# A change to a kernel

A Trainium2 kernel in raw Bass. Each change is traced through the code before it is run; then its result is given, and at the end why.

## The inputs

From the reference program:

~~~python
D_MODEL = 1024
BATCH = 1
SEQ = 512
DEPTH = 2
N_A = DEPTH // 2
N_B = DEPTH - N_A
PLE_DIM = 256
N_HEADS = 16
HEAD_DIM = 64
ROPE_DIM = 32
QK_DIM = HEAD_DIM + ROPE_DIM
Q_LORA = 384
KV_LORA = 256
MIX_WIDTH = N_HEADS * HEAD_DIM
MLA_IN = Q_LORA + KV_LORA + ROPE_DIM + MIX_WIDTH
SB_IN = 2 * MIX_WIDTH
ROPE_THETA = 10000.0
Q_BLOCK = 128
EPS = 1e-6
N_A_LAYERS = DEPTH // 2
N_B_LAYERS = DEPTH - N_A_LAYERS
CHUNK = 128
A_EXPAND = 2
A_WIDTH = A_EXPAND * D_MODEL
A_GROUPS = 16
A_GROUP_DIM = A_WIDTH // A_GROUPS
N_Q_HEADS = D_MODEL // HEAD_DIM
N_KV_HEADS = max(1, N_Q_HEADS // 8)
Q_PER_KV = N_Q_HEADS // N_KV_HEADS
B_WIDTH = N_Q_HEADS * HEAD_DIM
KV_WIDTH = N_KV_HEADS * HEAD_DIM
WINDOW = 128
EPS_2 = 1e-5
_drawn_inputs = setup_inputs
def setup_inputs(seed=0):
    out = dict(first_inputs(seed))
    for name, value in second_inputs(seed + 1).items():
        if name != "x":
            out[name + "_2"] = value
    return out
def setup_inputs(seed=0):
    import zlib
    import numpy as np
    out = dict(_drawn_inputs(seed))
    spreads = {}
    factors = {'mla_ln_g': 8.0,
     'mla_q_norm_g': 8.0,
     'mla_kv_norm_g': 8.0,
     'mla_q_head_g': 8.0,
     'mla_k_head_g': 8.0,
     'kv_ln_g': 8.0,
     'sb_ln_g': 8.0,
     'a_norm_g_2': 8.0,
     'a_ln_g_2': 31.36,
     'a_ln_b_2': 28.855,
     'a_bs_2': 8.0,
     'kv_norm_g_2': 23.258,
     'b_kv_2': 19.404,
     'b_norm_g_2': 21.512,
     'b_bq_2': 8.0,
     'b_sinks_2': 182.264,
     'final_norm_g_2': 20.359}
    for name, (base, spread) in spreads.items():
        noise = np.random.default_rng([zlib.crc32(name.encode()), seed]).standard_normal(out[name].shape)
        drawn = base * np.exp(spread * noise) if base else spread * noise
        out[name] = __import__('jax').numpy.asarray(drawn.astype(out[name].dtype))
    for name, factor in factors.items():
        out[name] = (out[name] * factor).astype(out[name].dtype)
    return out
~~~

## The kernel

This version passes the check below. Parts that the changes do not touch are left out, as marked.

~~~python
import numpy as np
from contextlib import ExitStack
import concourse.bass as bass
from concourse import mybir
F32 = mybir.dt.float32
F32R = mybir.dt.float32r
I32 = mybir.dt.int32
ALU = mybir.AluOpType
ACT = mybir.ActivationFunctionType
AX = mybir.AxisListType
P = 128
T = 512
MB = T // P
D = 1024
KD = D // P
HEADS = 16
PAIRS = HEADS // 2
# ... lines 18 to 23 left out
GROUPS = 16
# ... lines 25 to 33 left out
def constants():
# ... lines 35 to 54 left out
    at, cols = 0, {}
    for name, a in parts.items():
        cols[name] = (at, at + a.shape[1])
# ... lines 58 to 61 left out
        self.name, self.w, self.kt, self.groups, self.token_major = name, w, kt, groups, token_major
        self.acts, self.items = acts, items
        self.n = len(groups)
        self.lpg = (kt + 1) // 2
class Chain:
    def __init__(self, eng, sem):
        self.eng, self.sem, self.n, self.off = eng, sem, 0, 0
    def mark(self, ins):
        ins.then_inc(self.sem, 1)
        self.n += 1
        return self.n
    def wait(self, n):
        self.eng.wait_ge(self.sem, n + self.off)
# ... lines 75 to 85 left out
def build(nc, ctx, ins, out, cols):
    sems = {}
    def S(name):
        if name not in sems:
            sems[name] = ctx.enter_context(nc.semaphore(name))
        return sems[name]
# ... lines 92 to 102 left out
    w_hi = [keep(f"w_hi{s}", [P, 2, T], F32R) for s in range(2)]
    w_lo = [keep(f"w_lo{s}", [P, 2, T], F32R) for s in range(2)]
# ... lines 105 to 107 left out
    SGM = at[0]
    sgm = [keep(f"sgm{s}", [P, T]) for s in range(2)]
    sq = [keep(f"sq{s}", [P, T]) for s in range(2)]
    acc = keep("acc", [P, T])
# ... lines 112 to 114 left out
    ident, keep_t, inv_mla = (cst[:, slice(*cols[n])] for n in ("ident", "keep_t", "inv_mla"))
    ident_r = keep("ident_r", [P, P], F32R)
    neg_tri_r = keep("neg_tri_r", [P, P], F32R)
    neg_one_r = keep("neg_one_r", [P, P], F32R)
    causal_r = keep("causal_r", [P, P], F32R)
    strict_r = keep("strict_r", [P, P], F32R)
    window_r = keep("window_r", [P, 2 * P], F32R)
    ones = keep("ones", [P, P])
# ... lines 123 to 130 left out
    def put(name, shape, kb, dt=F32, of=None):
        off = (R2 if of is None else of) + int(kb * 1024)
        assert of is not None or off + int(np.prod(shape[1:])) * 4 <= nc.sbuf_usable_end, name
        return nc.alloc_sbuf_tensor_at(name, shape, dt, offset=off)
    ps = [nc.alloc_psum_tensor(f"ps{b}", [P, T], F32) for b in range(8)]
# ... lines 136 to 142 stand in the diff
    cqh, cql = put("cqh", [P, 5, T], 0, F32R), put("cql", [P, 5, T], 10, F32R)
    q_tok = put("q_tok", [P, MB, HEADS * QK], 20)
    kv_tok = put("kv_tok", [P, MB, HEADS, 2 * HD], 44)
# ... lines 146 to 169 left out
    v_g = put("v_g", [P, GROUPS, MB, P], 0)
    ug = put("ug", [P, GROUPS, T], 32)
    wsT = put("wsT", [P, GROUPS, P], 64)
    ws_tok = put("ws_tok", [P, GROUPS, P], 72)
    bs_all = put("bs_all", [P, GROUPS, P], 72)
    v_ring = [put(f"v_ring{s}", [P, MB, P], 80 + 2 * s) for s in range(2)] + [put(f"v_ring{2 + s}", [P, MB, P], 2 * s, of=SGM) for s in range(2)]
# ... lines 176 to 220 left out
    first_item, n_items = {}, 0
    for name, n in (("h_mla", 8), ("latent", 5), ("o_mla", 8), ("p0", 2), ("x0", 8), ("h_kv", 8), ("h_sb", 8), ("o_sb", 8),
                    ("p1", 2), ("x1", 8), ("h_g", 8), ("y", 16), ("h_bq", 8), ("h_bkv", 8), ("o_b", 8)):
        first_item[name] = n_items
# ... lines 225 to 263 left out
    lin, loads, n_groups = {}, [], 0
# ... lines 265 to 268 left out
    for L in LINEARS:
        lin[L.name] = L
        L.load0, L.group0 = len(loads), n_groups
        L.read, L.read0 = read_by.get(L.name, (L.name + "_read", 0))
# ... lines 273 to 278 left out
    def result_bank(m, half):
        return ps[4 * ((lin["b_out"].group0 + half) % 2) + m]
# ... lines 281 to 298 left out
    def _(sp_):
        sp_.dma_start(cst[:, :], ins["consts"][:, 0:ncst]).then_inc(S("cst_in"), 16)
        for m in range(MB):
            sp_.dma_start(x_tok[:, m, :], ins["x"][0, m * P:(m + 1) * P, :]).then_inc(S(f"x_in{m}"), 16)
        def load(r, i=None):
# ... lines 304 to 306 left out
            if r >= 4:
                sp_.wait_ge(S("lo_ready"), turn + (r - 3))
            src = src[:, :, c0:c0 + w] if i is None else src[:, :, bass.ds(i * (2 * T) + c0, w)]
            sp_.dma_start(stage[r % 4][:, 0:nk, 0:w], src).then_inc(loaded[r % 4], 16)
        for L in LINEARS:
            if L.name in LOOPED:
                with sp_.Fori(0, L.n // 2) as i:
                    for r in range(L.load0, L.load0 + 2 * L.lpg):
                        load(r, i)
# ... lines 316 to 321 stand in the diff
                sp_.dma_start(out[0, m * P:(m + 1) * P, h * T:(h + 1) * T], out_tok[:, m, h * T:(h + 1) * T]).then_inc(S("stored"), 16)
        sp_.wait_ge(S("stored"), 16 * 8)
    @block.tensor
    def _(pe):
        def three(bank, wh, wl, mh, ml, start, stop):
            pe.matmul(bank, wh, mh, start=start, stop=False)
            pe.matmul(bank, wh, ml, start=False, stop=False)
            return pe.matmul(bank, wl, mh, start=False, stop=stop)
        def group(L, g, i=None, before={}):
            G = L.group0 + g
            for l, last in ((0, "o_read"), (1, "o2_read")):
                if G == lin[f"out{l}"].group0 + 1:
                    pe.wait_ge(S(last), HEADS)
# ... lines 335 to 346 stand in the diff
                    pe.wait_ge(S("lo_ready"), (r + 1) + (0 if i is None else 2 * L.lpg * i))
# ... lines 348 to 363 stand in the diff
            if name in LOOPED:
                with pe.Fori(0, L.n // 2) as i:
                    for g in range(2):
                        group(L, g, i)
            else:
                for g in range(L.n):
                    group(L, g, before=late if g == L.n - 1 else {} if g else before if r is None else norm(r, L.group0))
        norm_bank = {lin[name].group0 + 1: r + 1 for r, name in enumerate(("mla_cq", "sh_k", "g_v", "b_q"))}
        def token_sums(r, bank, c):
            pe.wait_ge(S("acc_done"), 7 * (r + 1))
            for m in range(MB):
                t = pe.matmul(bank[:, c + m:c + m + 1], acc[:, m * P:(m + 1) * P], ones[:, 0:1], start=True, stop=True)
            t.then_inc(S("norm_done"), 1)
        def norm(r, G):
            bank = ps[4 * ((G + 1) % 2) + 3]
            def sums():
                if r:
                    pe.wait_ge(S(group_read[G - 1][0]), group_read[G - 1][1])
                token_sums(r, bank, 0)
            def spread():
                pe.wait_ge(S("diag_ok"), r + 1)
                pe.matmul(bank[:, :], ones[:, :], sq[0][:, :], start=True, stop=True).then_inc(S("rstd_done"), 1)
            return {6: sums, 7: spread}
        pe.wait_ge(S("cst_in"), 16)
        pe.wait_ge(S("rows_in"), 16)
# ... lines 389 to 402 stand in the diff
        def latents(first, last):
            def do():
                G = lin["q_up"].group0
                pe.wait_ge(S(group_read[G - 2][0]), group_read[G - 2][1])
                for k in range(first, last):
# ... lines 408 to 416 left out
        def to_T(s, ring, sem, bank=7):
            for m in range(MB):
                t = pe.transpose(ps[bank][0:QK, m * P:(m + 1) * P], ring[s][:, m, :], ident)
            t.then_inc(S(sem), 1)
# ... lines 421 to 438 left out
        def mla_probs_T(h, first):
            if not first:
                pe.wait_ge(S("pT_a"), h)
# ... lines 442 to 449 left out
        def mla_values(h, pair, first):
            pe.wait_ge(S("pT_a"), h + 1)
            pe.wait_ge(S("pT_b"), h + 1)
            pe.wait_ge(S("v_ok"), pair + 1)
            if not first:
                pe.wait_ge(S("o_read"), h)
            for j in range(MB):
                t = pe.matmul(ps[6][:, j * P:T], v_pair[:, j, :], prT[:, KEY_COL[j]:KEY_COL[j] + T - j * P],
                              start=j == 0, stop=j == MB - 1, skip_group_check=True)
            t.then_inc(S("o_done"), 1)
        def mla_pair(i, first=False, last=False):
            a, b = 2 * i, 2 * i + 1
            mla_scores(a, 0, first)
            if first:
                pe.wait_ge(S(group_read[G + 3][0]), group_read[G + 3][1])
# ... lines 465 to 476 left out
        G = lin["kv_up"].group0
        assert G % 2 == 0
        def first_head():
            pe.wait_ge(S(group_read[G + 2][0]), group_read[G + 2][1])
            pe.wait_ge(S("masks_ok"), 5)
# ... lines 482 to 485 left out
        mla_pair(0, first=True)
# ... lines 487 to 493 stand in the diff
                pe.wait_ge(S("p_in"), 16 * (l + 1))
                for k in range(2):
                    for m in range(MB):
                        t = pe.transpose(ps[4 + k][:, m * P:(m + 1) * P], p_tok[:, m, k * P:(k + 1) * P], ident)
                    t.then_inc(S("p_T"), 1)
            def spatial_weights():
                pe.wait_ge(S("o2_read"), HEADS)
                pe.wait_ge(S("src_ready"), source(first_item["p1"] + 1))
                pe.wait_ge(S("ws_in"), 16)
                for g in range(GROUPS):
# ... lines 504 to 510 stand in the diff
        linear("sh_k", 1)
# ... lines 512 to 554 left out
        G = lin["sb_q"].group0
        assert G % 2 == 0
        def first_scores():
            pe.wait_ge(S(group_read[G][0]), group_read[G][1])
# ... lines 559 to 576 left out
        for s in range(2):
            sb_step(HEADS - 2 + s, s, PAIRS - 1, scores=False)
        sb_values(HEADS - 1, 1, PAIRS - 1)
        linear("out1", before=on_the_way(1))
        linear("proj1")
        linear("gate1")
# ... lines 583 to 599 stand in the diff
        linear("b_kv")
        G = lin["b_gate"].group0
        assert G % 2 == 1
        def keys_and_q():
            pe.wait_ge(S(group_read[G][0]), group_read[G][1])
# ... lines 605 to 633 left out
        def win_values(h, s, e, first=False):
            pe.wait_ge(S("pwT_ok"), h + 1)
            if not first:
                pe.wait_ge(S("ow_read"), h)
            for j in range(MB):
                n = min(256, T - j * P)
                t = pe.matmul(ps[W_OUT][:, j * P:j * P + n], v_dup[:, e, j, :], pwT[s][:, j, 0:n],
                              start=j == 0, stop=j == MB - 1, skip_group_check=True)
            t.then_inc(S("ow_done"), 1)
        def win_q(i, bank=W_Q):
# ... lines 644 to 649 left out
        def win_pair(i, before, e, after):
            a, b = 2 * i, 2 * i + 1
            if before is not None:
                pe.wait_ge(S("wexp_done"), a)
            win_scores(b, 1, e)
            if before is None:
                pe.wait_ge(S(group_read[G + 1][0]), group_read[G + 1][1])
# ... lines 657 to 662 left out
            if after is not None:
                pe.wait_ge(S("bqT_ok"), i + 2)
                pe.wait_ge(S("wexp_done"), a + 1)
# ... lines 666 to 673 left out
        win_pair(3, 0, 0, 1)
        win_pair(4, 0, 1, 1)
# ... lines 676 to 691 stand in the diff
            t.then_inc(S("fin_T"), 1)
    @block.scalar
    def _(act):
        link = Chain(act, S("act_chain"))
        ahead = [0]
        def split_to(r, i=None):
            while ahead[0] <= r:
                split(ahead[0], i)
                ahead[0] += 1
        def split(r, i=None):
# ... lines 702 to 708 left out
            act.activation(w_hi[r % 2][:, 0:nk, 0:w], stage[r % 4][:, 0:nk, 0:w], ACT.Copy).then_inc(S("hi_ready"), 1)
        def hi(s):
# ... lines 711 to 715 left out
            else:
                act.wait_ge(S("src_ready"), source(s))
                act.activation(h, src, ACT.Copy).then_inc(S("act_hi"), 1)
        def used(name):
            act.wait_ge(S("ring_used"), end_load(name))
        def group_done(L, g, i=None):
            act.wait_ge(S("ring_used"), L.load0 + (g + 1) * L.lpg + (0 if i is None else i * 2 * L.lpg))
        def linear(name, read=None, extra=(), first=None, further=False, near=False):
# ... lines 724 to 730 stand in the diff
                for g in range(count):
                    for j in range(L.lpg):
                        split_to(L.load0 + g * L.lpg + j + 1, i)
                        if g and j < 2:
                            reads(g - 1, range(4) if L.lpg == 1 else range(2 * j, 2 * j + 2), i)
                        if extra:
                            extra.pop(0)()
                end = L.load0 + count * L.lpg
                split_to(end + (0 if near else 1), i)
                if first:
                    first()
                reads(count - 1, range(2), i)
                if further:
# ... lines 744 to 750 stand in the diff
                    groups(2, i)
                ahead[0] = end_load(name) + n
            else:
                groups(L.n)
            assert not extra
        def square(r, k):
            act.wait_ge(S("x_new"), 8 * r + k + 1)
            if k >= 2 or r:
                act.wait_ge(S("acc_done"), 7 * r + (max(1, k - 2) if k >= 2 else 0))
            act.activation(sq[k % 2][:, :], xT[:, k, :], ACT.Square).then_inc(S("sq_done"), 1)
# ... lines 761 to 766 left out
        def copy_to(t):
            def read(L, g, n, bank):
                act.activation(chunk(t, 4 * g + n), bank[:, :], ACT.Copy).then_inc(S(L.read), 1)
            return read
        def normed_rows(t, r):
            def read(L, g, n, bank):
                if g == 0 and n == 0:
                    act.wait_ge(S("nrm_ok"), r + 1)
                act.activation(t[:, n, g * T:(g + 1) * T], bank[:, :], ACT.Identity, scale=nrm[:, n:n + 1]).then_inc(S(L.read), 1)
# ... lines 776 to 801 stand in the diff
                for (a, b), to in (((0, Q_LORA), lat_ss[:, m:m + 1]), ((Q_LORA, Q_LORA + KV_LORA), lat_ss[:, MB + m:MB + m + 1]),
                                   ((Q_LORA + KV_LORA, 672), kr_ss[:, m, :])):
                    last = act.activation(lat_sq[:, m, a:b], proj[:, m, a:b], ACT.Square, accum_out=to)
            last.then_inc(S("lat_sq"), 1)
# ... lines 806 to 831 left out
        def head_T(h, s, sem, to, g, ok, bank=7):
            act.wait_ge(S(sem), h + 1)
# ... lines 834 to 852 left out
        def probs_T(h, first=False):
# ... lines 854 to 856 left out
            act.activation(prT[:, 0:T], ps[3][:, :], ACT.Copy).then_inc(S("pT_a"), 1)
        def o_hi(pair, buf, sem, name):
            act.wait_ge(S(sem), 2 * pair + 2)
            act.activation(chunk(buf, pair), tmp[0][:, :], ACT.Copy).then_inc(S("act_hi"), 1)
        def mla_pair(i, first=False, last=False):
# ... lines 862 to 874 left out
            probs(b, 1, between=None if last else lambda: head_T(a + 2, 0, "qT_done", qT, "q", "qT_ok"))
            if not last:
                head_T(a + 2, 0, "kT_done", kT, "k", "kT_ok")
            probs_T(b)
        mla_pair(0, first=True)
# ... lines 880 to 885 stand in the diff
                hi(s)
        def x_hi(l):
            def read(L, g, n, bank):
                hi(first_item[f"x{l}"] + 4 * g + n)
            return read
        def sigmoid(l, r, after):
# ... lines 892 to 915 left out
        def soft(h, s, first=False):
# ... lines 917 to 927 left out
            for p, (_, a, b) in enumerate(PIECES):
                link.wait(done[p])
                act.activation(sp[s][:, a:b], sp[s][:, a:b], ACT.Ln, bias=1.0).then_inc(S("soft_done"), 1)
# ... lines 931 to 937 left out
        def sb_values(i, first=False):
# ... lines 939 to 941 left out
            act.activation(v_pair2[:, :, :], vs, ACT.Copy).then_inc(S("v2_ok"), 1)
# ... lines 943 to 967 left out
        def v_read(L, g, n, bank):
# ... lines 969 to 972 left out
        def g_silu(L, g, n, bank):
# ... lines 974 to 976 left out
                act.wait_ge(S(L.read), 4 * g + (L.read0 + m + 1))
                act.activation(sgm[m % 2][:, :], sgm[m % 2][:, :], ACT.Silu).then_inc(S("gs_ready"), 1)
            for m in (n - 1, n):
# ... lines 980 to 986 stand in the diff
                g = 4 * i + s
                act.wait_ge(S("sv_free"), g + 1)
                act.activation(v_ring[s][:, :, :], v_g[:, bass.ds(g, 1), :, :], ACT.Copy).then_inc(S("vr_ok"), 1)
        linear("g_g", g_silu, further=True)
        def x_square(r, after=None):
# ... lines 992 to 1002 left out
        def win_q(i, first=False, bank=W_Q):
# ... lines 1004 to 1006 left out
            act.activation(bqT[:, :], ps[bank][:, :], ACT.Copy, scale=HD ** -0.5).then_inc(S("bqT_ok"), 1)
        def win_probs(h, s):
# ... lines 1009 to 1016 left out
            act.activation(es_w[s], es_w[s], ACT.Exp).then_inc(S("wexp_done"), 1)
        def win_probs_T(h, s):
# ... lines 1019 to 1023 left out
            act.activation(flat[:, T:T + 384], ps[W_PROBS + 1][:, 0:384], ACT.Copy).then_inc(S("pwT_ok"), 1)
# ... lines 1025 to 1035 left out
        def keys_and_q():
            for e in range(2):
                act.wait_ge(S("k2_T"), e + 1)
                act.activation(k2T[:, e, :], ps[W_SCORES[1] + e][:, :], ACT.Copy).then_inc(S("k2_ok"), 1)
# ... lines 1040 to 1043 left out
        linear("b_gate", first_silu, [nothing] * 6 + [keys_and_q, lambda: win_probs(0, 0)], near=True)
# ... lines 1045 to 1047 left out
        for n in range(4):
            silu_gate(lin["b_gate"], 1, n, None)
# ... lines 1050 to 1055 stand in the diff
        for h in range(2):
            act.wait_ge(S("fin_T"), 4 * h + 4)
            for m in range(2):
                act.activation(out_tok[:, m, h * T:(h + 1) * T], result_bank(m, h)[:, :], ACT.Identity, scale=nrm[:, m:m + 1])\
                   .then_inc(S("out_act"), 1)
    @block.vector
    def _(dve):
        link = Chain(dve, S("dve_chain"))
        ahead = [0]
        def split_to(r, i=None):
            while ahead[0] <= r:
                split(ahead[0], i)
                ahead[0] += 1
# ... lines 1069 to 1075 left out
        def lo(s):
            dve.wait_ge(S("act_hi"), s + 1)
            src, h, l = parts(s)
            name, k = item(s)
            if name in ROUND:
                dve.scalar_tensor_tensor(l, xT[:, k, :], gain(name, k), h, ALU.mult, ALU.subtract).then_inc(S("act_lo"), 1)
            else:
                dve.tensor_tensor(l, src, h, ALU.subtract).then_inc(S("act_lo"), 1)
        def tmp_free(name, k):
            if first_item[name] + k >= 2:
                dve.wait_ge(S("act_lo"), first_item[name] + max(k - 1, 0))
        def group_done(L, g, i=None):
            dve.wait_ge(S("ring_used"), L.load0 + (g + 1) * L.lpg + (0 if i is None else i * 2 * L.lpg))
        def linear(name, read=None, extra=(), then=None, first=None, further=False, near=False):
# ... lines 1090 to 1096 stand in the diff
                        if then and n % 2:
                            then(at, n - 1)
            def groups(count, i=None):
                for g in range(count):
                    for j in range(L.lpg):
                        split_to(L.load0 + g * L.lpg + j + 1, i)
                        if g and j < 2:
                            reads(g - 1, range(4) if L.lpg == 1 else range(2 * j, 2 * j + 2), i)
                        if extra:
                            extra.pop(0)()
                end = L.load0 + count * L.lpg
                split_to(end + (0 if near else 1), i)
                if first:
                    first()
                reads(count - 1, range(2), i)
                if further:
# ... lines 1113 to 1119 stand in the diff
                    groups(2, i)
                ahead[0] = end_load(name) + n
            else:
                groups(L.n)
            assert not extra
        def chunk(t, k):
            return t[:, k, :] if isinstance(k, int) else t[:, bass.ds(k, 1), :]
        def add_square(r, k):
            if k == 0:
                return
            dve.wait_ge(S("sq_done"), 8 * r + k + 1)
            if k > 1:
                dve.wait_ge(S("acc_done"), 7 * r + k - 1)
            dve.tensor_tensor(acc[:, :], sq[0][:, :] if k == 1 else acc[:, :], sq[k % 2][:, :], ALU.add).then_inc(S("acc_done"), 1)
        def mean_square(r, eps, sums):
            dve.wait_ge(S("norm_done"), r + 1)
            dve.tensor_scalar(nrm, sums, 1.0 / D, eps, ALU.mult, ALU.add).then_inc(S("nrm_in"), 1)
            dve.wait_ge(S("nrm_ok"), r + 1)
        def norm(r, eps, name):
            def do():
                bank = ps[4 * ((lin[name].group0 + 1) % 2) + 3]
                mean_square(r, eps, bank[:, 0:MB])
                for m in range(MB):
                    t = dve.tensor_scalar(sq[0][:, m * P:(m + 1) * P], ident, nrm[:, m:m + 1], None, ALU.mult)
                t.then_inc(S("diag_ok"), 1)
                dve.wait_ge(S("rstd_done"), r + 1)
                dve.tensor_copy(rstd[:, :], bank[:, :]).then_inc(S("rstd_ok"), 1)
            return do
        def nothing():
            pass
        def normed_to(t, r, scale=None):
            def read(L, g, n, bank):
                dve.wait_ge(S("rstd_ok"), r + 1)
                k = 4 * g + n
                to = t[n % 2][:, :] if isinstance(t, list) else chunk(t, k)
                if isinstance(t, list):
                    dve.wait_ge(S("sgm_free"), k + 1)
                if scale is None:
                    ins = dve.tensor_tensor(to, bank[:, :], rstd[:, :], ALU.mult)
                else:
                    ins = dve.scalar_tensor_tensor(to, bank[:, :], scale, rstd[:, :], ALU.mult, ALU.mult)
                ins.then_inc(S(L.read), 1)
            return read
        def stream(name, a, b, make):
# ... lines 1164 to 1167 left out
            lo(first_item[name] + b - 1)
        dve.memset(minus_half, -0.5).then_inc(S("half_set"), 1)
        dve.memset(ones[:, :], 1.0).then_inc(S("ones_ok"), 1)
        dve.memset(neg_one_r[:, :].bitcast(F32), -1.0).then_inc(S("ones_ok"), 1)
        dve.wait_ge(S("pos_in"), 16)
        dve.tensor_copy(pos_f[:, :], pos_i[:, :]).then_inc(S("pos_f"), 1)
# ... lines 1174 to 1187 stand in the diff
            for m in range(MB):
                t = dve.tensor_scalar(ang[:, m, :], inv_mla, pos[:, m:m + 1], None, ALU.mult)
            link(t)
            magic = 1.5 * 2.0 ** 23
            link(dve.tensor_scalar(turns, ang, 1.0 / (2.0 * np.pi), magic, ALU.mult, ALU.add))
            link(dve.tensor_scalar(turns, turns, -magic, None, ALU.add))
# ... lines 1194 to 1200 left out
            dve.tensor_scalar(turns, turns, float(np.pi / 2), None, ALU.add).then_inc(S("angles"), 2)
# ... lines 1202 to 1212 left out
        def normed_rows(t, bias=None):
# ... lines 1214 to 1235 left out
        def head_sums(ss, n, name, later=()):
            def read(L, g, m, bank):
# ... lines 1238 to 1242 left out
                dve.tensor_reduce(to.rearrange("p h m -> p m h"), sq_tok[:, :, 0:n].rearrange("p m (h d) -> p m h d", h=4),
                                  AX.X, ALU.add).then_inc(S("tok_red"), 1)
                dve.wait_ge(S("tok_red"), step)
                if name == "q":
                    dve.tensor_scalar(to, to, 1e-6 * QK, None, ALU.add).then_inc(S("q_ss_in"), 1)
                else:
                    link(dve.tensor_tensor(to, to, kr_ss.rearrange("p m o -> p o m").to_broadcast([P, 4, MB]), ALU.add))
                    dve.tensor_scalar(to, to, 1.0 / QK, 1e-6, ALU.mult, ALU.add).then_inc(S("k_ss_in"), 1)
            return read
        linear("q_up", head_sums(q_ss, 4 * QK, "q"))
        G = lin["kv_up"].n - 1
        linear("kv_up", head_sums(k_ss, 4 * HD, "k", (G,)), near=True)
        dve.wait_ge(S("q_ss_ok"), 4)
        def maxima(h):
# ... lines 1257 to 1260 left out
            last = None
            for r, j in enumerate(reversed(range(MB))):
# ... lines 1263 to 1267 left out
                last = (j, n)
# ... lines 1269 to 1281 left out
        def o_gate(h, s, pair, bank, done, read, name):
            dve.wait_ge(S(done), h + 1)
            dve.wait_ge(S("act_lo"), pair + first_item[name])
# ... lines 1285 to 1287 left out
        def o_lo(pair, h, l, name):
            dve.wait_ge(S("act_hi"), pair + (first_item[name] + 1))
            dve.tensor_tensor(chunk(l, pair), tmp[0][:, :], chunk(h, pair), ALU.subtract).then_inc(S("act_lo"), 1)
# ... lines 1291 to 1307 left out
        with dve.Fori(1, PAIRS - 1) as i:
            link.begin(i, 1, 16)
# ... lines 1310 to 1315 stand in the diff
            def make(k):
                s = first_item[f"p{l}"] + k
# ... lines 1318 to 1321 left out
        def add_out(l):
            def read(L, g, n, bank):
                k = 4 * g + n
                dve.tensor_tensor(xT[:, k, :], xT[:, k, :], bank[:, :], ALU.add).then_inc(S("src_ready"), 1)
# ... lines 1326 to 1328 left out
        def add_gated(r, after):
            def read(L, g, n, bank):
# ... lines 1331 to 1334 left out
                dve.tensor_tensor(xT[:, k, :], xT[:, k, :], sgm[k % 2][:, :], ALU.add).then_inc(S("x_new"), 1)
# ... lines 1336 to 1339 left out
        def rest_of_layer(l, r, after, meanwhile=nothing):
# ... lines 1341 to 1386 left out
        def spatial_weights():
            for q in range(4):
                dve.wait_ge(S("ws_T"), q + 1)
                dve.tensor_tensor(wsT[:, 4 * q:4 * q + 4, :], ps[4 + q][:, :].rearrange("p (g t) -> p g t", g=4),
                                  keep_t.rearrange("p (o t) -> p o t", o=1).to_broadcast([P, 4, P]), ALU.mult).then_inc(S("ws_ok"), 1)
        rest_of_layer(1, 2, "h_g", spatial_weights)
        def v_stats(L, g, n, bank):
            dve.wait_ge(S(L.read), 4 * g + (L.read0 + n + 1))
            dve.bn_stats(bn_st[:, n, g, :], v_g[:, 4 * g:4 * g + 4, n, :]).then_inc(S("bn_done"), 1)
        linear("g_v", v_stats, [nothing, nothing, norm(2, 1e-5, "g_v")])
        dve.wait_ge(S("bn_done"), 4 * MB)
        for m in range(MB):
            t = dve.bn_aggr(bn_mv[:, m, :], bn_st[:, m, :, :])
            if m < 3:
                t.then_inc(S(("sgm_free", "sv_free", "sv_read")[m]), (2, 4, 4)[m])
        link(t)
        dve.tensor_scalar(bn_rs, bn_mv[:, :, 1], 1e-5, None, ALU.add).then_inc(S("bn_in"), 1)
# ... lines 1404 to 1407 left out
        def two_gated(g, n):
            ks = [4 * g + n, 4 * g + n + 1]
            for s, k in enumerate(ks):
                dve.wait_ge(S("gs_ready"), k + 1)
                dve.tensor_tensor(chunk(ug, k), chunk(ug, k), sgm[s][:, :], ALU.mult).then_inc(S("sgm_free"), 1)
            for s, k in enumerate(ks):
                dve.wait_ge(S("sgm_free"), k + 3)
                dve.wait_ge(S("act_lo"), k + (first_item["y"] - 1))
                dve.tensor_tensor(tmp[s][:, :], chunk(ug, k), v_g[:, k, :, :] if isinstance(k, int) else v_g[:, bass.ds(k, 1), :, :],
                                  ALU.mult).then_inc(S("src_ready"), 1)
# ... lines 1418 to 1437 stand in the diff
                if k:
                    add_square(r, k - 1)
            return read
        linear("g_out", add_x(3, "h_bq"), further=True)
        lo(first_item["h_bq"] + KD - 1)
        add_square(3, KD - 1)
# ... lines 1444 to 1446 left out
        def win_maxima(h, s):
# ... lines 1448 to 1452 left out
            dve.tensor_scalar(es_w[s], nb_w[s], (sink[:, h:h + 1] if isinstance(h, int) else sink[:, bass.ds(h, 1)]), None, ALU.add).then_inc(S("wnb_done"), 1)
        def win_normalize(h, s):
            dve.wait_ge(S("wexp_done"), h + 1)
# ... lines 1456 to 1480 left out
        with dve.Fori(4, PAIRS - 1) as i:
            link.begin(i, 4, 8)
# ... lines 1483 to 1491 stand in the diff
            for m in (2, 3):
                dve.tensor_scalar(out_tok[:, m, h * T:(h + 1) * T], result_bank(m, h)[:, :], nrm[:, m:m + 1], None, ALU.mult)\
                   .then_inc(S("out_dve"), 1)
    @block.gpsimd
    def _(pool):
        link = Chain(pool, S("pool_chain"))
        def root(ap, n, given, count, ready):
# ... lines 1499 to 1505 stand in the diff
            pool.dma_start(p_tok[:, :, :], ins["p"][l, 0].rearrange("(m p) c -> p m c", p=P)).then_inc(S("p_in"), 16)
        for k in range(1, KD):
            pool.wait_ge(S("sq_done"), k + 1)
            if k > 1:
                pool.wait_ge(S("acc_done"), k - 1)
            pool.tensor_tensor(acc[:, :], sq[0][:, :] if k == 1 else acc[:, :], sq[k % 2][:, :], ALU.add).then_inc(S("acc_done"), 1)
# ... lines 1512 to 1515 left out
        def rotate(to, src, w, s, add_sem):
# ... lines 1517 to 1519 left out
            pool.tensor_tensor(to, to, rope_b[s][:, :, :], ALU.add).then_inc(S(add_sem), 1)
# ... lines 1521 to 1560 left out
        def kq_parts(to_h, to_l, pair, rows, done):
            def of_pair(t, cs=slice(0, T)):
                return t[rows, pair, cs] if isinstance(pair, int) else t[rows, bass.ds(pair, 1), cs]
            for n, t in enumerate((kT_sh, qT_sb)):
                last = pool.tensor_copy(to_h[n][rows, :], of_pair(t))
            link(last)
            for n, t in enumerate((kT_sh, qT_sb)):
                for c in (T // 2, 0):
                    cs = slice(c, c + T // 2)
                    last = pool.tensor_tensor(to_l[n][rows, cs], of_pair(t, cs), to_h[n][rows, cs], ALU.subtract)
            last.then_inc(S("kq_ok"), done)
# ... lines 1572 to 1584 left out
        pool.wait_ge(S("kq_ok"), HEADS)
        pool.dma_start(ws_tok[:, :, :], ins["a_ws_2"][0].rearrange("g t s -> t g s")).then_inc(S("ws_in"), 16)
        pool.wait_ge(S("o2_read"), HEADS)
# ... lines 1588 to 1595 left out
        for m in range(MB):
            pool.wait_ge(S("v_n"), m + 1)
            v = v_g[:, :, m, :]
            pool.tensor_tensor(v, v, ln_g[:, :].rearrange("p (g d) -> p g d", g=GROUPS), ALU.mult).then_inc(S("v_done"), 1)
            pool.wait_ge(S("v_done"), 2 * m + 1)
            pool.tensor_tensor(v, v, ln_b[:, :].rearrange("p (g d) -> p g d", g=GROUPS), ALU.add).then_inc(S("v_done"), 1)
        pool.wait_ge(S("sv_free"), 4 + GROUPS)
        pool.dma_start(bkv_all[:, :], ins["b_kv_2"].partition_broadcast(P)).then_inc(S("rows2_in"), 16)
        pool.wait_ge(S("sgm_free"), 2 + GROUPS)
# ... lines 1605 to 1622 left out
        for half in range(2):
            pool.tensor_tensor(k_dup[:, :, :, half * HD:(half + 1) * HD], r, t, ALU.add).then_inc(S("kv_dup"), 1)
# ... lines 1625 to 1630 left out
        def win_rotate(i):
# ... lines 1632 to 1634 left out
            pool.tensor_tensor(bqr[:, :, :], bqr[:, :, :], bq_t[:, :, :], ALU.add).then_inc(S("bq_ok"), 1)
        def win_o_lo(i):
            pool.wait_ge(S("act_hi"), i + (first_item["o_b"] + 1))
            pool.tensor_tensor(chunk(a0l, i), tmp[0][:, :], chunk(a0h, i), ALU.subtract).then_inc(S("act_lo"), 1)
# ... lines 1639 to 1655 left out
def kernel(**inputs):
# ... lines 1657 to 1659 left out
    consts, cols = constants()
# ... lines 1661 to 1667 left out
    ins = {name: nc.dram_tensor(f"in_{name}", a.shape, mybir.dt.from_np(a.dtype), kind="ExternalInput").ap() for name, a in arrays.items()}
# ... lines 1669 to 1672 left out
~~~

## The check

Each version is built for the chip and then run in the instruction-level simulator with its race detector on. The run must end, and the outputs must be finite and agree with the reference within bounds. A version can fail by a data race, a semaphore race, a deadlock, NaN or inf, wrong values, a read of memory that it has not written, or a refusal by the build. The simulator fills memory that was never written with NaN and refuses most reads of bytes that still belong to an earlier tile. The race detector takes semaphore waits and drains, with what follows from them, as order. Queue order serves between TensorE's matmuls and transposes, except in the row-tile case below; on another engine it does not order a compute instruction's write after an earlier compute instruction's read, whatever the distance. It also counts as data races, when nothing orders them, two engines on one PSUM bank and 32-partition quadrant, reads included; two matmuls from different row tiles of one tiling mode into one bank and quadrant; and two Pool instructions in which different Q7 cores both read or both write the same 16 partitions, the cores being counted from each operand's start partition. A wait on an engine's compute instruction covers its earlier compute instructions. Most reads of SBUF or PSUM bytes last written under another tensor's name are refused, padding included.

## Change 1, to the kernel above

~~~diff
--- before.py
+++ after.py
@@ -136,7 +136,7 @@
     a1h, a1l = put("a1h", [P, KD, T], 0, F32R), put("a1l", [P, KD, T], 16, F32R)
     x_tok = put("x_tok", [P, MB, D], 32)
     nmask = cols["window"][1] - cols["neg_tri"][0]
-    masks = put("masks", [P, nmask], 0)
+    masks = put("masks", [P, nmask], 12)
     p_tok = put("p_tok", [P, MB, PLE], 0, of=SGM)
     pTh, pTl = put("pTh", [P, 2, T], 52, F32R), put("pTl", [P, 2, T], 56, F32R)
     pe_out = put("pe_out", [P, KD, T], 32)
@@ -316,6 +316,8 @@
             else:
                 for r in range(L.load0, end_load(L.name)):
                     load(r)
+                    if r == 3:
+                        sp_.dma_start(masks[:, :], ins["consts"][:, cols["neg_tri"][0]:cols["window"][1]]).then_inc(S("masks_in"), 16)
         for h in range(2):
             for m in (0, 2, 1, 3):
                 sp_.wait_ge(S(("out_act", "out_dve")[m // 2]), 2 * h + m % 2 + 1)
@@ -335,12 +337,23 @@
                     pe.wait_ge(S("src_ready"), source(first_item[f"p{l}"] + 1))
             if G == lin["out1"].group0 + 1:
                 pe.wait_ge(S("ws_ok"), 4)
+            if G == lin["b_out"].group0 + 1:
+                pe.wait_ge(S("ow_read"), HEADS)
+            if G == lin["g_g"].group0 + 1:
+                pe.wait_ge(S("sv_read"), 4 + GROUPS)
             if G in norm_bank:
                 pe.wait_ge(S("rstd_ok"), norm_bank[G])
             banks = ps[4 * (G % 2):4 * (G % 2) + 4]
             if G >= 2:
                 pe.wait_ge(S(group_read[G - 2][0]), group_read[G - 2][1] + (0 if i is None else 8 * i))
             w = L.groups[g][1]
+            def products(k, n):
+                r = L.load0 + g * L.lpg + k // 2
+                wh, wl, (ah, al) = w_hi[r % 2], w_lo[r % 2], L.acts[k]
+                sl = slice(n * P, (n + 1) * P)
+                if L.token_major:
+                    return three(banks[n][:, 0:w], ah[:, sl], al[:, sl], wh[:, k % 2, 0:w], wl[:, k % 2, 0:w], k == 0, k == L.kt - 1)
+                return three(banks[n][:, :], wh[:, k % 2, sl], wl[:, k % 2, sl], ah, al, k == 0, k == L.kt - 1)
             for k in range(L.kt):
                 r = L.load0 + g * L.lpg + k // 2
                 if k % 2 == 0:
@@ -348,16 +361,15 @@
                 pe.wait_ge(S("act_lo"), L.items[k] + 1)
                 if k in before:
                     before[k]()
-                wh, wl, (ah, al) = w_hi[r % 2], w_lo[r % 2], L.acts[k]
-                last_k = k == L.kt - 1
+                if r == len(loads) - 1:
+                    if k == L.kt - 1:
+                        for n in range(4):
+                            products(k - 1, n)
+                            products(k, n).then_inc(S("bank_done"), 1)
+                    continue
                 for n in range(4):
-                    sl = slice(n * P, (n + 1) * P)
-                    stop = last_k
-                    if L.token_major:
-                        mm = three(banks[n][:, 0:w], ah[:, sl], al[:, sl], wh[:, k % 2, 0:w], wl[:, k % 2, 0:w], k == 0, stop)
-                    else:
-                        mm = three(banks[n][:, :], wh[:, k % 2, sl], wl[:, k % 2, sl], ah, al, k == 0, stop)
-                if k % 2 == 1 or last_k:
+                    mm = products(k, n)
+                if k % 2 == 1 or k == L.kt - 1:
                     mm.then_inc(S("ring_used"), 1)
         def linear(name, r=None, before={}, late={}):
             L = lin[name]
@@ -389,14 +401,14 @@
         pe.wait_ge(S("pos_f"), 1)
         pe.transpose(ps[7][:, 0:64], gains_row[:, :], ident[0:64, 0:64])
         pe.transpose(ps[7][:, 64:64 + MB], pos_f[:, :], ident[0:MB, 0:MB]).then_inc(S("gains_T"), 1)
-        for k in range(KD):
-            if k == 7:
-                pe.wait_ge(S("gains_ok"), 2)
-            for m in range(MB):
-                if k == 0:
-                    pe.wait_ge(S(f"x_in{m}"), 16)
+        for m in range(MB):
+            pe.wait_ge(S(f"x_in{m}"), 16)
+            for k in range(KD):
+                if m == 0 and k == 7:
+                    pe.wait_ge(S("gains_ok"), 2)
                 t = pe.transpose(ps[k][:, m * P:(m + 1) * P], x_tok[:, m, k * P:(k + 1) * P], ident)
-            t.then_inc(S("x_T"), 1)
+                if m == MB - 1:
+                    t.then_inc(S("x_T"), 1)
         pe.wait_ge(S("ones_ok"), 2)
         pe.wait_ge(S("x_new"), 4)
         linear("mla_cq", 0)
@@ -487,7 +499,6 @@
         with pe.Fori(1, PAIRS - 1) as i:
             mla_pair(i)
         mla_pair(PAIRS - 1, last=True)
-        mla_values(HEADS - 1, PAIRS - 1, False)
         def on_the_way(l):
             assert lin[f"out{l}"].group0 % 2 == 0
             def extra_inputs():
@@ -504,7 +515,9 @@
                     t = pe.transpose(ps[4 + g // 4][:, (g % 4) * P:(g % 4 + 1) * P], ws_tok[:, g, :], ident)
                     if g % 4 == 3:
                         t.then_inc(S("ws_T"), 1)
-            return {2: extra_inputs, 6: spatial_weights} if l else {2: extra_inputs}
+            if l:
+                return {2: extra_inputs, 6: spatial_weights}
+            return {1: lambda: mla_values(HEADS - 1, PAIRS - 1, False), 2: extra_inputs}
         linear("out0", before=on_the_way(0))
         linear("proj0")
         linear("gate0")
@@ -583,17 +596,16 @@
         linear("g_v", 2)
         linear("g_u")
         assert lin["g_g"].group0 % 2 == 0
-        pe.wait_ge(S("g_read"), 36)
         with pe.Fori(0, GROUPS // 4) as i:
             for s in range(4):
                 g = 4 * i + s
                 pe.wait_ge(S("vr_ok"), g + 1)
+                pe.wait_ge(S("g_read"), 36 + s + 1)
                 pe.wait_ge(S("sv_read"), g + 1)
                 for c in range(MB):
-                    t = pe.matmul(ps[s][:, c * P:(c + 1) * P], v_ring[s][:, c, :], wsT[:, bass.ds(g, 1), :],
+                    t = pe.matmul(ps[4 + s][:, c * P:(c + 1) * P], v_ring[s][:, c, :], wsT[:, bass.ds(g, 1), :],
                                   start=c == 0, stop=c == MB - 1, skip_group_check=True)
                 t.then_inc(S("sv_free"), 1)
-        pe.wait_ge(S("sv_read"), 4 + GROUPS)
         linear("g_g")
         linear("g_out")
         linear("b_q", 3)
@@ -676,16 +688,20 @@
         with pe.Fori(5, 7) as i:
             win_pair(i, 1, 1, 1)
         win_pair(7, 1, 1, None)
-        win_values(HEADS - 1, 1, 1)
-        pe.wait_ge(S("act_lo"), first_item["o_b"] + 8)
-        linear("b_out")
+        pe.wait_ge(S("wexp_done"), HEADS)
+        linear("b_out", before={1: lambda: win_values(HEADS - 1, 1, 1)})
         for k in range(KD):
             pe.wait_ge(S("fin_ready"), k + 1)
             if k % 4 == 0:
                 G = lin["b_out"].group0 + k // 4
                 pe.wait_ge(S(group_read[G][0]), group_read[G][1])
             if k == KD - 1:
-                token_sums(4, result_bank(3, 1), T - MB)
+                for n, (sem, count, t) in enumerate((("acc_done", 7 * 4 + 6, acc), ("sq_done", 8 * 4 + 8, sq[1]))):
+                    pe.wait_ge(S(sem), count)
+                    for m in range(MB):
+                        last = pe.matmul(result_bank(3, 1)[:, T - MB + m:T - MB + m + 1], t[:, m * P:(m + 1) * P], ones[:, 0:1],
+                                         start=n == m == 0, stop=n == 1, skip_group_check=True)
+                last.then_inc(S("norm_done"), 1)
                 pe.wait_ge(S("nrm_in"), 5)
             for m in range(MB):
                 t = pe.transpose(result_bank(m, k // 4)[:, (k % 4) * P:(k % 4 + 1) * P], sg[:, k, m * P:(m + 1) * P], ident)
@@ -724,7 +740,8 @@
             L, extra = lin[name], list(extra)
             def reads(g, banks, i=None):
                 if read:
-                    group_done(L, g, i)
+                    if L.load0 + (g + 1) * L.lpg < len(loads):
+                        group_done(L, g, i)
                     for n in banks:
                         read(L, g if i is None else g + 2 * i, n, ps[4 * ((L.group0 + g) % 2) + n])
             def groups(count, i=None):
@@ -744,7 +761,7 @@
                     split_to(end + 2, i)
                 reads(count - 1, range(2, 4), i)
             if name in LOOPED:
-                n = 3 if further else 2
+                n = 3 if further else 1 if near else 2
                 split_to(L.load0 + n - 1)
                 with act.Fori(0, L.n // 2) as i:
                     ahead[0] = L.load0 + n
@@ -776,26 +793,30 @@
             return read
         act.dma_start(gains_row[:, :], ins["gains"]).then_inc(S("rows_in"), 16)
         act.dma_start(pos_i[:, :], ins["positions"][0].rearrange("(m p) -> m p", p=P)).then_inc(S("pos_in"), 16)
+        act.preload_act_table_set("silu_and_others")
         act.wait_ge(S("gains_ok"), 2)
         for k in range(KD):
             hi(first_item["h_mla"] + k)
-            square(0, k)
-            if k in (1, 3):
+            if k % 2 == 0 and k < 4:
                 split_to(k // 2)
-        act.wait_ge(S("masks_in"), 16)
-        m0 = cols["neg_tri"][0]
-        for t, name in ((neg_tri_r, "neg_tri"), (causal_r, "causal"), (strict_r, "strict_t"), (window_r, "window")):
-            a, b = cols[name]
-            act.activation(t[:, :], masks[:, a - m0:b - m0], ACT.Copy).then_inc(S("masks_ok"), 1)
-        act.wait_ge(S("cst_in"), 16)
-        act.activation(ident_r[:, :], ident, ACT.Copy).then_inc(S("masks_ok"), 1)
+            else:
+                for j in (k - 1, k) if k < 4 else (k,):
+                    square(0, j)
+        def the_masks():
+            act.wait_ge(S("masks_in"), 16)
+            m0 = cols["neg_tri"][0]
+            for t, name in ((neg_tri_r, "neg_tri"), (causal_r, "causal"), (strict_r, "strict_t"), (window_r, "window")):
+                a, b = cols[name]
+                act.activation(t[:, :], masks[:, a - m0:b - m0], ACT.Copy).then_inc(S("masks_ok"), 1)
+            act.wait_ge(S("cst_in"), 16)
+            act.activation(ident_r[:, :], ident, ACT.Copy).then_inc(S("masks_ok"), 1)
         def nothing():
             pass
         def sin_cos():
             act.wait_ge(S("angles"), 2)
             act.activation(sin_t[:, :, :], ang, ACT.Sin).then_inc(S("sin_ok"), 1)
             act.activation(cos_t[:, :, :], turns, ACT.Sin).then_inc(S("sin_ok"), 1)
-        linear("mla_cq", extra=[nothing] * 4 + [sin_cos])
+        linear("mla_cq", extra=[nothing] * 3 + [the_masks, sin_cos])
         def latent_squares():
             act.wait_ge(S("mla_cq_read"), 8)
             for m in range(MB):
@@ -880,6 +901,7 @@
         with act.Fori(1, PAIRS - 1) as i:
             mla_pair(i)
         mla_pair(PAIRS - 1, last=True)
+        split_to(lin["out0"].load0 + 1)
         o_hi(PAIRS - 1, a0h, "o_read", "o_mla")
         def extra_inputs(l):
             for s in items(f"p{l}", 0, 2):
@@ -980,7 +1002,7 @@
                 act.wait_ge(S("src_ready"), 4 * g + (m + source(first_item["y"])))
                 act.activation(chunk(yh, 4 * g + m), tmp[m % 2][:, :], ACT.Copy).then_inc(S("act_hi"), 1)
         linear("g_v", v_read)
-        linear("g_u")
+        linear("g_u", near=True)
         act.wait_ge(S("v_done"), 2 * MB)
         with act.Fori(0, GROUPS // 4) as i:
             for s in range(4):
@@ -1050,6 +1072,7 @@
         with act.Fori(3, PAIRS - 1) as i:
             win_pair(i)
         win_pair(PAIRS - 1, last=True)
+        split_to(lin["b_out"].load0 + 1)
         o_hi(PAIRS - 1, a0h, "ow_read", "o_b")
         linear("b_out", x_square(4))
         act.wait_ge(S("nrm_ok"), 5)
@@ -1090,7 +1113,8 @@
             L, extra = lin[name], list(extra)
             def reads(g, banks, i=None):
                 if read:
-                    group_done(L, g, i)
+                    if L.load0 + (g + 1) * L.lpg < len(loads):
+                        group_done(L, g, i)
                     at = g if i is None else g + 2 * i
                     for n in banks:
                         read(L, at, n, ps[4 * ((L.group0 + g) % 2) + n])
@@ -1113,7 +1137,7 @@
                     split_to(end + 2, i)
                 reads(count - 1, range(2, 4), i)
             if name in LOOPED:
-                n = 3 if further else 2
+                n = 3 if further else 1 if near else 2
                 split_to(L.load0 + n - 1)
                 with dve.Fori(0, L.n // 2) as i:
                     ahead[0] = L.load0 + n
@@ -1174,14 +1198,17 @@
         dve.wait_ge(S("gains_T"), 1)
         dve.tensor_copy(gains[:, :], ps[7][:, 0:64]).then_inc(S("gains_ok"), 1)
         dve.tensor_copy(pos[:, :], ps[7][:, 64:64 + MB]).then_inc(S("gains_ok"), 1)
-        for k in range(KD):
+        def take_x(k):
             dve.wait_ge(S("x_T"), k + 1)
             dve.tensor_copy(xT[:, k, :], ps[k][:, :]).then_inc(S("x_new"), 1)
-            if k:
-                lo(first_item["h_mla"] + k - 1)
-            if k in (1, 3):
+        for k in range(4):
+            take_x(k)
+        for k in range(KD):
+            lo(first_item["h_mla"] + k)
+            if k % 2 == 0 and k < 4:
                 split_to(k // 2)
-        lo(first_item["h_mla"] + KD - 1)
+            if k < 4:
+                take_x(4 + k)
         def angles():
             dve.wait_ge(S("gains_ok"), 2)
             dve.wait_ge(S("cst_in"), 16)
@@ -1310,6 +1337,7 @@
             mla_pair(i)
         link.end(PAIRS - 2)
         mla_pair(PAIRS - 1)
+        split_to(lin["out0"].load0 + 1)
         o_gate(HEADS - 1, 1, PAIRS - 1, ps[6], "o_done", "o_read", "o_mla")
         o_lo(PAIRS - 1, a0h, a0l, "o_mla")
         def extra_input(l):
@@ -1418,20 +1446,22 @@
             for s, k in enumerate(ks):
                 dve.wait_ge(S("act_hi"), k + (first_item["y"] + 1))
                 dve.tensor_tensor(chunk(yl, k), tmp[s][:, :], chunk(yh, k), ALU.subtract).then_inc(S("act_lo"), 1)
-        linear("g_u", normed_to(ug, 2))
+        linear("g_u", normed_to(ug, 2), near=True)
         dve.wait_ge(S("bs_in"), 16)
         with dve.Fori(0, GROUPS // 4) as i:
             for s in range(4):
                 g = 4 * i + s
                 dve.wait_ge(S("sv_free"), g + 5)
                 bias = bs_all[:, bass.ds(g, 1), :].to_broadcast([P, MB, P])
-                dve.tensor_tensor(v_g[:, bass.ds(g, 1), :, :], ps[s][:, :].rearrange("p (c t) -> p c t", c=MB), bias, ALU.add)\
+                dve.tensor_tensor(v_g[:, bass.ds(g, 1), :, :], ps[4 + s][:, :].rearrange("p (c t) -> p c t", c=MB), bias, ALU.add)\
                    .then_inc(S("sv_read"), 1)
         dve.wait_ge(S("sv_read"), 4 + GROUPS)
         linear("g_g", normed_to(sgm, 2), then=two_gated, further=True)
         def add_x(r, after=None):
             def read(L, g, n, bank):
                 k = 4 * g + n
+                if not after and g:
+                    dve.wait_ge(S("bank_done"), n + 1)
                 dve.tensor_tensor(xT[:, k, :], xT[:, k, :], bank[:, :], ALU.add).then_inc(S("x_new"), 1)
                 if after and k:
                     lo(first_item[after] + k - 1)
@@ -1483,9 +1513,9 @@
             win_pair(i)
         link.end(PAIRS - 5)
         win_pair(PAIRS - 1, last=True)
+        split_to(lin["b_out"].load0 + 1)
         o_gate(HEADS - 1, 1, PAIRS - 1, ps[W_OUT], "ow_done", "ow_read", "o_b")
         linear("b_out", add_x(4))
-        add_square(4, KD - 1)
         mean_square(4, 1e-5, result_bank(3, 1)[:, T - MB:T])
         for h in range(2):
             dve.wait_ge(S("fin_T"), 4 * h + 4)
@@ -1499,7 +1529,6 @@
             if given:
                 pool.wait_ge(S(given), count)
             return pool.tensor_tensor(ap, ap, minus_half[:, 0:n], ALU.pow).then_inc(S(ready), 1)
-        pool.dma_start(masks[:, :], ins["consts"][:, cols["neg_tri"][0]:cols["window"][1]]).then_inc(S("masks_in"), 16)
         for w, name in enumerate(("mla_q_head_g", "mla_k_head_g")):
             pool.dma_start(head_g[:, w, :], ins[name][0].partition_broadcast(P)).then_inc(S("head_in"), 16)
         def extra_input(l):
~~~

### Trace

1. Hunks in order.
- `masks` moves from 0 to 12 KiB; its DMA moves from the Pool queue to SP, after load 3.
- PE `group`: `b_out` group 1 waits `ow_read`, `g_g` group 1 waits `sv_read`; `products` factors out the matmuls; the very last load is done bank by bank with `bank_done`.
- PE x transposes: m becomes the outer loop, banks 0 to 7, `x_T`.
- `mla_values(15)` moves from before `linear("out0")` into `before` at k=1 of out0 group 0.
- Spatial matmuls move from ps[0..3] to ps[4..7], with `g_read` 36+s+1.
- `win_values(15)` moves into b_out at k=1; `wexp_done` is waited first.
- The final sums use `acc` plus `sq[1]`.
- ACT and DVE: last-load reads skip `group_done`; `near` in looped linears gives n=1; startup is reordered; a table preload is added; `the_masks` becomes an extra; `split_to(load0 + 1)` comes before the last `o_hi`/`o_gate`; `g_u` becomes near; `add_x` waits `bank_done`.

2. Masks. Could latent data at 12 KiB (inside `cql`, 10 to 20) overwrite them before ACT copies them? DVE writes `cql` through `lo`, which waits `act_hi`; ACT issues those `hi` calls after `the_masks`, and the race rule lets a wait on an engine's compute instruction cover its earlier compute instructions. PE waits `masks_ok` 5 in `first_head`. The SP DMA follows loads 0 to 3, which wait for nothing in `ring`/`lo_ready` (only `r >= 4` does), so no cycle forms. Other tenants of 12 KiB during `mla_cq` are in left-out lines. Nothing printed conflicts.

3. Startup. Can ACT and DVE block each other? DVE: take 0..3, lo0, split 0, take 4, lo1, take 5, lo2, split 1, take 6, lo3, take 7. ACT: hi0, split 0, hi1, squares 0 and 1, hi2, split 1, hi3, squares 2 and 3. Square 2 waits `acc_done` 1, which Pool gives after `sq_done` 2. Square 3 rewrites sq[1], read by that same first add. DVE's split 0 needs `hi_ready` from ACT's split 0, which follows only hi0. No cycle. PE writes ps[7] with x at m=0 only after `gains_ok` 2, and `x_T` rises only after m=3 of each k, so DVE never reads a bank still being written.

4. Spatial banks. Does 36+s+1 release ps[4+s]? Before the change 36 released ps[0..3], the banks of g_u group 2 (`g_g.group0` is even, so g_u's four groups end on banks 4 to 7). Group 3's four reads then make 37..40, one per bank, and DVE reads n in order. `sv_read` starts at 4, so g=4 needs 5, the read of g=0. g_g group 0 uses ps[0..3] under `group_read[G - 2]`; group 1 uses ps[4..7] and waits `sv_read` 20. DVE writes `sgm`, under two `v_ring` slots, only after `sv_free` reached 20. Closed by `pe.wait_ge(S("sv_read"), 4 + GROUPS)`.

5. `near` looped: one load is split ahead at entry; the body ends with `split_to(end + 0)`, again one ahead; `ahead[0] = end_load(name) + 1` agrees. g_g then splits load0+1 and load0+2, the latter after PE used load0, which needs only the pre-split load0. No cycle.

6. out0. What do banks 0 to 3 hold when group 0 begins? `on_the_way` asserts `lin[f"out{l}"].group0 % 2 == 0`, so `banks = ps[0:4]`. ACT's `probs_T` copies `act.activation(prT[:, 0:T], ps[3][:, :], ACT.Copy).then_inc(S("pT_a"), 1)`: ps[3] holds head 15's transposed probabilities, all 128 partitions and 512 columns.

Before the change PE ran `mla_values(HEADS - 1, ...)` first, with `pe.wait_ge(S("pT_a"), h + 1)` = 16, so ps[3] had been read before out0 wrote it. Now that call sits in `{1: lambda: mla_values(...)}`, run at k=1. At k=0 the loop `for n in range(4): mm = products(k, n)` already writes ps[0], ps[1], ps[2] and ps[3] with start=True.

7. Does another wait cover ps[3] at k=0? Taken one at a time:
- `group_read[G - 2]` is kv_up's group 2, read before the heads began.
- The `o_read` and `src_ready` waits are for `group0 + 1` only.
- `lo_ready` for out0.load0: DVE's kv_up is `near=True`, whose `split_to(end)` already split out0's first load before the heads. It is satisfied long before head 15. The new `split_to(lin["out0"].load0 + 1)` governs load0+1, first wanted at k=2.
- `act_lo` for items[0], pair 0 of `o_mla`, was met when pair 0 finished.
- Within `mla_pair(last)`, the printed `mla_probs_T` waits `pT_a` for h = 15, meaning head 14's copy. A wait for 16 is printed only in `mla_values(15)`. Part of `mla_pair` is left out, but ACT ends its last pair with `probs_T(b)`, the answer to PE's transposes of head 15.

So the PE write of ps[3] at k=0 and ACT's read of ps[3] for head 15 have no order. The Trainium skill's PSUM page says that two engines on one bank and quadrant at once raise a collision, and nothing in hardware arbitrates. PE may also overwrite probabilities before they are copied, which would damage values as well.

8. b_out, the sister move. b_gate.group0 is odd, so b_out.group0 is odd: group 0 takes ps[4..7] and group 1 takes ps[0..3]. There the change adds `pe.wait_ge(S("wexp_done"), HEADS)` for score banks, and `ow_read` before group 1. `W_PROBS` and `W_OUT` are defined in left-out lines; values at k=1 require them among 0 to 3. No circle: pair 7's `act_lo` is wanted only at k=7, after `win_values`, and load0+1 is split before `o_gate`. The out0 site received no comparable wait.

9. Tail. The last load does k=6 and k=7 per bank, `bank_done` n+1 releasing each bank; DVE waits it in `add_x` for g=1, and `ring_used` is not needed by the skipped `group_done`. The sums take `acc_done` 34 (squares 0..6) and `sq_done` 40 with sq[1] (k=7), accumulating after one start=True; four columns start by one clear and the rest overwrite clear bits, then add. That agrees with the skill's per-column `has_written` rule. The table preload touches no tile.

10. The finding that stands is step 7. It depends on no count left out: the ps[3] read, the even group and the k=1 placement are all printed. Only an unseen wait for head 15's copy inside the last pair could close it. A deadlock has no support in the traced waits. The forecast is that the race detector stops the run at out0's first products, PE writing ps[3] against ACT's copy of it.

Verdict before the run: it fails with a data race (chance of passing: 20 in 100).

### Result

The version failed with a data race.

~~~text
PsumBankConflict: PSUM bank conflict (core 0): Activation READ(ps3) and the earlier PE WRITE(ps3) both use PSUM bank 3, partitions 0-31, and nothing orders them: the earlier instruction is PE instruction #1171 and engine Activation is only synchronized with PE instructions through #1159.
Prior Instruction I-1758 :  PE Matmult out=[dt.float32@ps3_set:[[512, 128], [1, 512]]] in=[dt.float32r@a0h_50_set:[[4096, 128], [1, 512]], dt.float32r@w_lo0_58_set+384:[[1024, 128], [1, 128]]] start_tensor_calc=False stop_tensor_calc=False tile_size=(128, 128) tile_position=(0, 0) 
Current Instruction I-7070 : ACT Activation wait:S[o_done]>=15 out=[dt.float32@prT_97_set:[[1280, 128], [1, 512]]] in=[dt.float32@ps3_set:[[512, 128], [1, 512]], 0, 1, 0] func=ActivationFunctionType.Copy  update:S[pT_a]++1
~~~

## Trying a fix

Steps 6 and 7 found this fault. PE instruction #1171 writes ps3 from a0h and w_lo0 in out0 group 0; ACT's prT copy waits `o_done` 15 and is only synchronized with PE through #1159. PE must wait `pT_a` 16 before k=0; `mla_values` may stay at k=1.

~~~diff
--- before.py
+++ after.py
@@ -518,5 +518,5 @@
             if l:
                 return {2: extra_inputs, 6: spatial_weights}
-            return {1: lambda: mla_values(HEADS - 1, PAIRS - 1, False), 2: extra_inputs}
+            return {0: lambda: pe.wait_ge(S("pT_a"), HEADS), 1: lambda: mla_values(HEADS - 1, PAIRS - 1, False), 2: extra_inputs}
         linear("out0", before=on_the_way(0))
         linear("proj0")
~~~

The wait runs before the k=0 products, so ACT's last read of ps[3] precedes PE's write; ACT's earlier reads of the score banks are covered too. The copy needs `o_done` 15, which precedes out0, so no cycle is expected. Banks 4 and 5 stay guarded by `pT_b` inside `mla_values`. The remaining risk is a fault hidden later, in the spatial banks, in b_out, whose window banks are defined in left-out lines, or in the tail. Chance of passing: 82 in 100.

The patched version failed with a data race.

~~~text
RaceCondition: Single-core race (core 0)
WRITE(w_hi1_57) without proper synchronization with prior op WRITE(w_hi1_57) which is Activation instruction #628, but this WRITE is only synchronized with Activation instructions through #626.
Prior Instruction I-7775 : ACT Activation wait:S[ring_used]>=112 out=[dt.float32r@w_hi1_57_set:[[1024, 128], [1, 1024]]] in=[dt.float32@stage1_53_set:[[1024, 128], [1, 1024]], 0, 1, 0] func=ActivationFunctionType.Copy  update:S[hi_ready]++1
Current Instruction I-7797 : ACT Activation wait:S[ring_used]>=R[Activation_tmp_7794] out=[dt.float32r@w_hi1_57_set:[[1024, 128], [1, 1024]]] in=[dt.float32@stage1_53_set:[[1024, 128], [1, 1024]], 0, 1, 0] func=ActivationFunctionType.Copy  update:S[hi_ready]++1
~~~

### A second try, on top of the first

The bank conflict is gone; another fault that it hid now shows. ACT #628 and the current instruction both write w_hi1 from stage1, and ACT is synchronized only through #626. Entry to g_u, a loop, is the likely place. `linear("g_v", v_read)` is not near, so its `split_to(end + 1)` has already split g_u's load0 and load0+1. With near, `n` is 1: `split_to(L.load0)` does nothing, yet `ahead[0] = L.load0 + n` steps back and the body splits load0+1 again. DVE has the same slip. Every pass must enter and leave with one lead, so the repair must match g_v's two. Dropping `near=True` from both g_u calls does that; making g_v near would only move the mismatch to its entry.

~~~diff
--- before.py
+++ after.py
@@ -1003,5 +1003,5 @@
                 act.activation(chunk(yh, 4 * g + m), tmp[m % 2][:, :], ACT.Copy).then_inc(S("act_hi"), 1)
         linear("g_v", v_read)
-        linear("g_u", near=True)
+        linear("g_u")
         act.wait_ge(S("v_done"), 2 * MB)
         with act.Fori(0, GROUPS // 4) as i:
@@ -1447,5 +1447,5 @@
                 dve.wait_ge(S("act_hi"), k + (first_item["y"] + 1))
                 dve.tensor_tensor(chunk(yl, k), tmp[s][:, :], chunk(yh, k), ALU.subtract).then_inc(S("act_lo"), 1)
-        linear("g_u", normed_to(ug, 2), near=True)
+        linear("g_u", normed_to(ug, 2))
         dve.wait_ge(S("bs_in"), 16)
         with dve.Fori(0, GROUPS // 4) as i:
~~~

Both engines enter g_u two loads ahead, and each body ends two ahead, as in the version that passed. g_g then needs only load0+2 at entry. Splitting g_g's load0+1 waits for PE to finish g_u, which depends on no spatial result, so no cycle appears. The first try's wait stays. The moved spatial banks, b_out's early start and the new tail sums have not been reached by the detector yet, and they carry the remaining risk. Chance of passing: 80 in 100.

The patched version passed the check.

The patched version was not run on a chip. The `pT_a` wait was run alone in the first try, where the bank conflict was gone and the run got as far as the second fault. The restored lead into g_u was run only together with that wait. Both are cures, but the second gives up g_u's `near`. The second try guessed at `LOOPED`. Its "making g_v near would only move the mismatch to its entry" is false: `bn_st[:, n, g, :]` shows g_v unrolled, so `split_to` tolerates loads already split at entry and near leaves one. Both g_v calls were another place to mend.

## Why change 1 failed

The first rule comes from the check's text: two engines on one PSUM bank and quadrant need an order. In the original kernel the early `mla_values(HEADS - 1, PAIRS - 1, False)` gave it, through `pe.wait_ge(S("pT_a"), h + 1)` before any out0 product.

The second fault has a rule of the code's own: once the `split_to(L.load0 + n - 1)` before the `Fori` has run, the loads split ahead must equal both what `ahead[0]` assumes and what the body leaves. That call makes up a shorter lead, as it does for g_g, but it cannot take back a longer one. Otherwise a load is split twice or left out. Before the change all three were two for g_u. An unrolled linear needs no such match at entry, because `while ahead[0] <= r` skips loads already split; it only has to leave no more than the next loop assumes.

On a chip the first fault could do harm: `start=True` can overwrite probabilities not yet copied, and the Trainium skill's PSUM page says colliding accesses raise `PSUM_COLLISION` and that colliding reads mostly return wrong data.

The trace in hindsight. The forecast was right. Steps 6 and 7 decided it, and the result settles step 10's doubt about an unseen wait in the last pair.

Step 5 is false: "one load is split ahead at entry". In the failing version `linear("g_v", v_read)` lacks `near`, so two are. The first try's run reached this second fault once the first was gone, and the patched version passed with g_u's two-load lead restored. That g_u is in `LOOPED` is not printed, but the register in the current instruction's wait shows a loop.

Step 2 rests on left-out lines for other tenants, step 4 on g_read's base, and step 8 on a guess at `W_PROBS` and `W_OUT`. The patched version keeps those three moves, and the check passed it.

To carry over. When a block of matmuls is moved later past other PE work, list the waits it carried and check each bank the overtaking work writes for a read or a write by another engine that only those waits had covered. When a loop's lead is changed, check that the code before it leaves no more than the lead that the loop assumes, that the split at its entry makes up any shortfall, and that its body leaves that same lead.
